# A change to a kernel

A Trainium2 kernel in raw Bass. Each change is traced through the code before it is run; then its result is given, and at the end why.

## The inputs

From the reference program:

~~~python
D_MODEL = 1024
BATCH = 1
SEQ = 256
DEPTH = 2
MLSTM_INNER = 2 * D_MODEL
MLSTM_HEADS = 4
MLSTM_HEAD_DIM = MLSTM_INNER // MLSTM_HEADS
MLSTM_CONV = 4
QKV_BLOCK = 4
MLSTM_CHUNK = 128
S5_GROUP = 16
S5_GROUPS = D_MODEL // S5_GROUP
S5_STATE = 64
S5_CHUNK = 128
DT_MIN = 0.001
DT_MAX = 0.1
D_FF = 2816
N_EXPERTS = 8
TOP_K = 2
N_EVEN = (DEPTH + 1) // 2
N_ODD = DEPTH // 2
DEEPNORM_ALPHA = (2 * DEPTH) ** 0.25
DEEPNORM_BETA = (8 * DEPTH) ** -0.25
LN_EPS = 1e-5
GRID_W = 64
CTX_LEN = 256
N_MIXERS = 3
EPS = 1e-6
ROPE_BASE = 10000.0
Q_BLOCK = 128
N_MOD = 6
MLA_HEADS = 8
MLA_NOPE = 128
MLA_ROPE = 64
MLA_V = 128
MLA_Q_RANK = 384
MLA_KV_RANK = 256
HG_HEADS = 8
HG_DK = D_MODEL // HG_HEADS
HG_DV = D_MODEL // HG_HEADS
HG_CHUNK = 64
DF_HEADS = 8
DF_DQK = D_MODEL // (2 * DF_HEADS)
DF_DV = 2 * DF_DQK
D_FF_2 = -(-(8 * D_MODEL) // (3 * 256)) * 256
N_MLA = (DEPTH + N_MIXERS - 1) // N_MIXERS
N_HG = (DEPTH + N_MIXERS - 2) // N_MIXERS
N_DF = DEPTH // N_MIXERS
def setup_inputs(seed=0):
    out = dict(first_inputs(seed))
    for name, value in second_inputs(seed + 1).items():
        if name != "x":
            out[name + "_2"] = value
    return out
def setup_inputs(seed=0):
    import zlib
    import numpy as np
    out = dict(_drawn_inputs(seed))
    spreads = {}
    factors = {'ada_b': 3.279,
     'ln_mix_g': 2.729,
     'ln_mix_b': 2.83,
     'ln_ffn_g': 2.924,
     'ln_ffn_b': 2.824,
     'mlstm_conv_b': 6.962,
     'mlstm_norm_w': 8.0,
     'mlstm_skip': 8.0,
     's5_lambda_re': 64.0,
     's5_lambda_im': 40.512,
     's5_b_re': 64.0,
     's5_b_im': 64.0,
     's5_c_re': 46.016,
     's5_c_im': 64.0,
     's5_log_dt': 55.424,
     's5_b_glu': 6.132,
     'norm1_w_2': 7.053,
     'norm2_w_2': 6.452,
     'mla_q_norm_w_2': 8.0,
     'mla_kv_norm_w_2': 8.0,
     'mla_qn_w_2': 8.0,
     'mla_qr_w_2': 8.0,
     'mla_kn_w_2': 8.0,
     'mla_kr_w_2': 8.0,
     'hg_o_norm_w_2': 27.082}
    for name, (base, spread) in spreads.items():
        noise = np.random.default_rng([zlib.crc32(name.encode()), seed]).standard_normal(out[name].shape)
        drawn = base * np.exp(spread * noise) if base else spread * noise
        out[name] = jnp.asarray(drawn.astype(out[name].dtype))
    for name, factor in factors.items():
        out[name] = (out[name] * factor).astype(out[name].dtype)
    return out
~~~

## The kernel

This version passes the check below. Parts that the changes do not touch are left out, as marked.

~~~python
from contextlib import ExitStack
import numpy as np
import concourse.bass as bass
from concourse import mybir
P = 128
F32 = mybir.dt.float32
ALU = mybir.AluOpType
ACT = mybir.ActivationFunctionType
AX = mybir.AxisListType
D = 1024
T = 256
DC = D // P
# ... lines 13 to 18 left out
DH = DI // NH
HC = DH // P
CONV = 4
FF = 2816
FC = FF // P
FSTEPS = FC // 2
NE = 8
SLOTS = 96
# ... lines 27 to 30 left out
AH = 8
# ... lines 32 to 34 left out
RING = 6
SLOT = 2048
NB = 4
BANK = 512
LEVELS = [1, 2, 4, 8, 16, 32, 64]
ADA_STAGES = {"a": (0, 6), "b": (6, 18), "c": (24, 24)}
def shape_constants():
    p = np.arange(P)
    parts = {}
    def put(name, a):
        full = np.zeros((P, a.shape[1]), np.float32)
# ... lines 46 to 56 left out
    put("before", np.tile((np.arange(NE)[None] < np.arange(NE)[:, None]).reshape(1, -1), (P, 1)))
# ... lines 58 to 79 left out
    where, at = {}, 0
# ... lines 81 to 84 left out
def reserve(counts):
    first, n = {}, 0
    for name, k in counts:
        first[name] = n
# ... lines 89 to 143 left out
            if k == 0 and h:
                seq.append(("O", h - 1, 0))
    return seq + [("O", AH - 1, 0)]
ATTN_SEQ = attention_sequence()
# ... lines 148 to 162 stand in the diff
    with ExitStack() as ctx:
        signals = {}
        def S(name):
            if name not in signals:
                signals[name] = ctx.enter_context(nc.semaphore(name))
            return signals[name]
        def sb(name, shape, scope=ctx):
            return scope.enter_context(nc.sbuf_tensor(name, shape, F32))
        loaded = [S(f"slot_loaded{i}") for i in range(RING)]
        tile_begun = S("tile_begun")
        bank_full = [S(f"bank_full{i}") for i in range(NB)]
        bank_out = [S(f"bank_out{i}") for i in range(NB)]
        psum = ctx.enter_context(nc.psum_tensor("psum", [P, 8, BANK], F32))
        ring = sb("ring", [P, RING, SLOT])
# ... lines 177 to 179 left out
        xT = sb("xT", [P, DC, T])
        mod = sb("mod", [P, 4, 48, 2])
# ... lines 182 to 194 left out
        ident, ones = c_("ident"), c_("ones")
# ... lines 196 to 201 left out
        def wait_tile(pe, t, it=None, per=0):
            more = sum(n for m, n in more_loads.items() if m <= t and m % RING == t % RING)
            pe.wait_ge(loaded[t % RING], val(16 * (t // RING + 1 + more), it, 16 * (per // RING)))
        def wait_free(pe, j, it=None, per=0):
            if it is not None or j // NB > 0:
                pe.wait_ge(bank_out[j % NB], val(j // NB, it, per // NB))
        def wait_full(eng, j, it=None, per=0):
            eng.wait_ge(bank_full[j % NB], val(j // NB + 1, it, per // NB))
        def full(ins, j):
            ins.then_inc(bank_full[j % NB], 1)
        def out_of(ins, j):
            ins.then_inc(bank_out[j % NB], 1)
        def wait_out(eng, j, it=None, per=0):
            eng.wait_ge(bank_out[j % NB], val(j // NB + 1, it, per // NB))
        def bank(j):
            return psum[:, j % NB, :]
# ... lines 218 to 275 left out
        act_in = sb("act_in", [P, DC, T])
        first = ctx.enter_context(ExitStack())
        xm = sb("xm", [P, IC, T + 4], first)
        zs = sb("zs", [P, IC, T], first)
        work = ExitStack()
# ... lines 281 to 288 left out
        earlier, slots = order_[:, 0], order_[:, 1]
# ... lines 290 to 309 left out
        ffn_bufs = {"ffn0": (hid, sil)}
        work = ExitStack()
# ... lines 312 to 331 left out
        def turn(k, p):
            return rot[:, :, k, bass.ds(p, 1), :].rearrange("p h o t -> p o h t").broadcast_to([P, 2, 2, SL // 2])
        def halves_of(a):
            return a.rearrange("p k (h t) -> p k h t", h=2)
        work = ExitStack()
# ... lines 337 to 363 left out
        ctxT = sb("ctxT", [P, DC, T], second)
        norm_gain = sb("norm_gain", [P, DC, 2], second)
        halves = (xT, ctxT)
        work = ExitStack()
# ... lines 368 to 402 left out
        work = ExitStack()
# ... lines 404 to 414 left out
        N_GATE_UP = 2 * FSTEPS
# ... lines 416 to 420 left out
        PRODUCT_AT = {1: (0, 0), 2: (0, 1), 5: (1, 0), 7: (1, 1), 3: (2, 0), 4: (2, 1), 6: (3, 0)}
        def product_bank(side, m):
            b, half = PRODUCT_AT[m]
# ... lines 424 to 426 left out
        def weight_quarters(n):
            tile = ring[:, (tile_of["ffn2"] + n) % RING]
# ... lines 429 to 431 left out
            kp = 2 if (n - N_GATE_UP) % 6 < 5 else 1
            v = tile[:, 0:kp * 1024].rearrange("p (k e q f s) -> p k e q f s", k=kp, e=2, q=2, f=2)
            return {(f, e): v[:, :, e, :, f] for f in range(2) for e in range(2)}
        def weight_sums(n):
            w4 = w_sums[:, n % 2]
            if n < N_GATE_UP:
                return [w4[:, i].rearrange("p (k s) -> p k s", s=P) for i in range(4)]
            kp = 2 if (n - N_GATE_UP) % 6 < 5 else 1
            return [w4[:, i, 0:kp * 256].rearrange("p (k q s) -> p k q s", k=kp, q=2) for i in range(4)]
        work = ExitStack()
# ... lines 442 to 457 left out
        def queries(h, a, b):
            at = h * T + a * P
            return span(ework2, at, [[2 * b, P // (2 * b)], [AH * T + b, 2], [1, b]])
        def att_blocks(g, cross):
            s, t = (1, 0) if cross else (0, 0)
            at = s * AH * T2 + 2 * g * T2 + T + t
            return span(lf, at, [[T2, 2], [(-1 if cross else 1) * AH * T2 + P, 2], [1, P]])
        z_x_sums = ework2.rearrange("p k h t -> p (k h t)").rearrange("p (i k t) -> p i k t", i=4, t=T)
        z_w_sums = itok.rearrange("p a d -> p (a d)").rearrange("p (n i s) -> p n i s", n=2, i=4)
        z_first, z_with_two, z_with_sixth = z_spare, act_in[:, 4:6], act_in[:, 6]
        def z_quarters(i):
            v = ring[:, (tile_of["hg_z"] + i) % RING].rearrange("p (e k f s) -> p e k f s", e=2, k=4, f=2)
            return {(f, e): v[:, e, :, f] for f in range(2) for e in range(2)}
        def z_sums(i):
            return [z_w_sums[:, i % 2, m].rearrange("p (k s) -> p k s", s=P) for m in range(4)]
# ... lines 473 to 481 stand in the diff
            return x.rearrange("p h (n t) -> p h n t", t=2 * b)[:, :, :, b:2 * b]
        out_tok = ework2.rearrange("p k h t -> p (k h t)")[:, 0:2 * D].rearrange("p (a d) -> p a d", a=2)
        block = ctx.enter_context(nc.Block())
        @block.sync
        def _(sp):
            def load(t, width, shape, src, it=None, per=0):
                if it is not None or t >= RING:
                    sp.wait_ge(tile_begun, val(t - RING + 2, it, per))
                dst = ring[:, t % RING, 0:width]
                for pattern, dims in shape:
                    dst = dst.rearrange(pattern, **dims)
                sp.dma_start(dst, src).then_inc(loaded[t % RING], 16)
            def load_cols(t, mat, n0, n, k0=0, kc=DC, it=None, per=0):
                src = mat[k0 * P:(k0 + kc) * P].rearrange("(c p) n -> p c n", p=P)[:, :, bass.ds(n0, n)]
                load(t, kc * n, [("p (c n) -> p c n", dict(c=kc))], src, it, per)
# ... lines 497 to 508 left out
            def ffn(t0, gate, up, down, steps=FSTEPS):
                def pair(t, s, it):
                    e = s // FSTEPS if steps > FSTEPS else 0
                    for i, mat in enumerate((gate, up)):
                        rows = mat[bass.ds(e * D, D)] if steps > FSTEPS else mat
                        load_cols(t + i, rows, (s % FSTEPS) * 256, 256, it=it, per=6)
                pair(t0, 0, None)
                def body(it, j):
                    s = step_of(it, j, 2)
                    t = t0 + 2 + 3 * j
                    pair(t, s + 1, it)
                    load_rows(t + 2, down, s * 256, it=it, per=6)
                repeat(sp, steps - 1, 2, body)
                load_rows(t0 + 3 * steps - 1, down, (steps - 1) * 256)
            def stage_prep():
                sp.dma_start(cst[:], const[:, 0:cst.shape[1]]).then_inc(S("params_in"), 16)
                sp.wait_ge(S("prow_zero"), 1)
                for dst, src in prow_dmas:
                    sp.dma_start(dst, src).then_inc(S("params_in"), 16)
                sp.dma_start(xtok[:], w["x"][0].rearrange("(a p) d -> p a d", p=P)).then_inc(S("x_in"), 16)
                for i, name in enumerate(("mlstm_wq", "mlstm_wk", "mlstm_wv")):
                    src = w[name][0].rearrange("(c n) i o -> (n i) c o", n=32)
                    sp.dma_start(qkv_small[:, i], src).then_inc(S("mlstm_small_in"), 16)
# ... lines 532 to 535 left out
            def stage_mlstm():
                t0 = tile_of["m_in"]
# ... lines 538 to 541 left out
                t0 = tile_of["m_out"]
# ... lines 543 to 547 left out
            def stage_s5():
# ... lines 549 to 552 left out
                t0, glu = tile_of["glu"], w["s5_w_glu"][0]
# ... lines 554 to 556 left out
            def stage_moe():
                w13, down = w["moe_w13"][0], w["moe_w2"][0]
                def gate_up_part(t, dst, q, i, g0, n):
                    e, c = chunk_at(q, g0)
                    src = w13[e, 2 * i * P:2 * (i + 1) * P].rearrange("(k p) (u n) -> p k u n", p=P, u=2)
                    for u in range(2):
                        sp.dma_start(dst[:, :, u, g0 * P:(g0 + n) * P], src[:, :, u, c * P:(c + n) * P]
                                     ).then_inc(loaded[t % RING], 16)
                for n, (kind, q, i) in enumerate(EXPERT_TILES):
# ... lines 566 to 570 left out
                    sp.wait_ge(tile_begun, t - RING + 2)
# ... lines 572 to 577 left out
            def stage_mla():
                sp.wait_ge(S("experts_done"), 1)
                sp.dma_start(ctx_tok, w["ctx_2"][0].rearrange("(a p) d -> p a d", p=P)).then_inc(S("ctx_in"), 16)
                mat, t = w["mla_w_in_2"][0], tile_of["mla_in"]
                load_cols(t, mat, 0, 256)
                load_cols(t + 1, mat, 256, 256)
                load_cols(t + 2, mat, 512, 192)
                mat, t = w["mla_w_uq_2"][0], tile_of["mla_uq"]
                for i in range(3):
                    load_cols(t + i, mat, 576 * i, 576 if i < 2 else 384, kc=QR // P)
                mat, t = w["mla_w_ukv_2"][0], tile_of["mla_ukv"]
                for i in range(2):
# ... lines 590 to 605 stand in the diff
                    load_cols(tile_of["hg_z"] + i, mat, D + 256 * i, 256)
                for i in range(4):
                    load_cols(tile_of["hg_q"] + i, mat, 256 * i, 256)
                for i in range(4):
                    load_cols(tile_of["hg_i"] + i, mat, 3 * D + 256 * i, 256)
                for i in range(4):
                    load_cols(tile_of["hg_g"] + i, mat, 4 * D + 256 * i, 256)
# ... lines 613 to 623 stand in the diff
            stage_prep()
            stage_ada0()
            stage_mlstm()
            stage_ffn0()
# ... lines 628 to 630 left out
            stage_ffn2()
# ... lines 632 to 635 left out
        def _(pe):
            def mm_pair(t, j, src, kc=DC, start=True, stop_=True, it=None, per_t=0, per_j=0, width=256, before=None):
# ... lines 638 to 640 left out
                for n in range(2):
                    for k in range(kc):
# ... lines 643 to 647 left out
                        if n == 0 and k == 0:
                            last.then_inc(tile_begun, 1)
# ... lines 650 to 655 left out
            def turn(j, srcs, rows=P):
                wait_free(pe, j)
                for i, src in enumerate(srcs):
                    n = src.shape[0]
                    m = src.free_size()
                    last = pe.transpose(bank(j)[0:m, i * P:i * P + n], src, ident[0:n, 0:n])
                full(last, j)
            def ada_columns(stage, s, n):
# ... lines 664 to 670 left out
                for m in range(4):
                    at = (4 * s + m) * n + (24 if stage == "b" else 0)
# ... lines 673 to 731 left out
            def ffn(name, steps, ready, before_last=None):
                hid = ffn_bufs[name][0]
                t0 = tile_of[name]
                mm_pair(t0, step_job(name, 0), lambda k: act_in[:, k], before=ready)
                mm_pair(t0 + 1, step_job(name, 0) + 1, lambda k: act_in[:, k])
                def down(t, i, last_step=False):
                    wait_tile(pe, t)
                    wait_out(pe, step_job(name, i) + 1)
                    for n in range(DC):
                        for k in range(2):
                            last = pe.matmul(psum[:, NB + n // 2, (n % 2) * T:(n % 2 + 1) * T],
                                             ring[:, t % RING, k * D + n * P:k * D + (n + 1) * P],
                                             hid[:, i % 2, k], start=i == 0 and k == 0 and n % 2 == 0,
                                             stop=last_step and k == 1,
                                             skip_group_check=True)
                            if n == 0 and k == 0:
                                last.then_inc(tile_begun, 1)
                        if last_step and n % 2:
                            last.then_inc(S(f"{name}_sum"), 1)
                    if not last_step:
                        last.then_inc(S(f"{name}_down"), 1)
# ... lines 753 to 1021 left out
                    def gate_up(t, q, i):
                        wait_tile(pe, t)
                        tile = ring[:, t % RING].rearrange("p (k u n) -> p k u n", k=2, u=2)
                        for r in range(3):
                            for k in range(2):
                                for g in range(4):
                                    at = chunk_at(q, g)[0] * SLOTS + 32 * r
                                    last = pe.matmul(psum[32 * g:32 * g + 32, r, 0:2 * P].rearrange("p (u n) -> p u n", u=2),
                                                     xe[:, 2 * i + k, at:at + 32], tile[:, k, :, g * P:(g + 1) * P],
                                                     start=i == 0 and k == 0, stop=i == 3 and k == 1, skip_group_check=True)
                                    if (r, k, g) == (0, 0, 0):
                                        last.then_inc(tile_begun, 1)
                            if i == 3:
                                last.then_inc(S("moe_round_full"), 1)
# ... lines 1036 to 1040 left out
                    def down(t, q, i):
                        wait_tile(pe, t)
                        pe.wait_ge(S("moe_hidden_turned"), q + 1)
                        for g in (2 * i, 2 * i + 1):
                            e, c = chunk_at(q, g)
                            if c == 0:
                                pe.wait_ge(*((S("moe_y_out"), e) if e else (S("scatterT_out"), 4)))
                            for r in range(3):
                                for b in range(4):
                                    a = (g % 2) * D + b * T
                                    last = pe.matmul(psum[32 * b:32 * b + 32, DOWN + r // 2, (r % 2) * T:(r % 2 + 1) * T],
                                                     q_hidT[:, q % 2, r, 32 * g:32 * g + 32], ring[:, t % RING, a:a + T],
                                                     start=c == 0 and r != 1, stop=c == FC - 1, skip_group_check=True)
                                    if (g % 2, r, b) == (0, 0, 0):
                                        last.then_inc(tile_begun, 1)
                            if c == FC - 1:
                                last.then_inc(S("moe_y_full"), 1)
# ... lines 1058 to 1262 left out
            def stage_ffn2():
                rms2(1, rms_sq2)
                t0 = tile_of["ffn2"]
# ... lines 1266 to 1293 left out
                def down(n):
# ... lines 1295 to 1298 left out
                    quarter, sums, kp = weight_quarters(n), weight_sums(n), 2 if kk < 5 else 1
                    operands = {1: (quarter[0, 0], lambda g: hid2[:, 2 * g, 0:T]),
# ... lines 1301 to 1310 left out
                    for at, (q, m) in enumerate(order):
# ... lines 1312 to 1320 left out
                        held, moving = operands[m]
                        for k in range(kp):
                            last = pe.matmul(product_bank(q, m), held[:, k, q], moving(2 * kk + k),
                                             start=kk == 0 and k == 0 and m in (1, 5, 3, 6), stop=kk == 5,
                                             skip_group_check=True)
# ... lines 1326 to 1336 left out
            def stage_hg():
                rms2(2, rms_sq_hg)
                def forget_tile(i):
# ... lines 1340 to 1342 left out
                    quarter, sums, side = z_quarters(i), z_sums(i), i % 2
                    operands = {1: (quarter[0, 0], lambda k: a2[:, k, 0:T]),
# ... lines 1345 to 1417 left out
                wait_out(pe, job_of["hg_wk"] + 7)
# ... lines 1419 to 1432 left out
                wait_out(pe, job_of["hg_state"] + 3)
                for h in range(AH):
# ... lines 1435 to 1438 left out
                    for d in range(2):
                        last = pe.matmul(o, state[:, d, h, T:T + P], (qf, qb)[d][:, h], start=False, stop=d == 1,
                                         skip_group_check=True)
# ... lines 1442 to 1452 left out
                pe.wait_ge(S("o_inverse_ready"), 1)
                for i in range(4):
                    j = job_of["hg_spread"] + i
                    wait_free(pe, j)
                    for n in range(4):
                        last = pe.matmul(bank(j)[:, n * P:(n + 1) * P],
                                         inverse_o[:, 4 * i + n:4 * i + n + 1].broadcast_to([P, P]), ident, start=True, stop=True)
                    full(last, j)
                for i in range(4):
                    mm_pair(tile_of["hg_o"] + i, job_of["hg_o"] + i, lambda k: ework[:, 1, k],
# ... lines 1463 to 1474 stand in the diff
            stage_ffn0()
            stage_s5()
            stage_moe()
            stage_mla()
            stage_ffn2()
# ... lines 1480 to 1483 left out
        def _(act):
# ... lines 1485 to 1497 left out
            def mod_rows_out(stage, s):
                act.wait_ge(tile_begun, tile_of[f"ada_{stage}"] + 2 * s + 2)
                act.activation(mod_rows, psum[:, 6, :], ACT.Copy).then_inc(S("mod_rows_out"), 1)
            def silu_steps(name, steps, between=None, before_last=None):
                sil = ffn_bufs[name][1]
                def body(it, i):
                    j = step_job(name, i)
                    wait_full(act, j, it, 4)
                    if it is not None or i >= 2:
                        wait_out(act, step_job(name, i - 2) + 1, it, 4)
                    out_of(act.activation(sil[:, i % 2].rearrange("p a t -> p (a t)"), bank(j), ACT.Silu), j)
                body(None, 0)
                body(None, 1)
                if between is not None:
                    between()
                after_two(act, steps - 1, 2, body)
                if before_last is not None:
                    before_last()
                body(None, steps - 1)
# ... lines 1517 to 1724 left out
            def stage_mla():
# ... lines 1726 to 1734 left out
                for kind, m, c in MLA_SEQ:
# ... lines 1736 to 1741 left out
                    elif kind == "P":
# ... lines 1743 to 1747 left out
                        at = c if n > 1 else h
# ... lines 1749 to 1754 left out
                for kind, h, k in ATTN_SEQ:
                    if kind == "S":
                        act.wait_ge(S("max_ready"), 3 * h + k + 1)
                        for a in range(1 if k < 2 else 2):
                            n = T2 if k < 2 else T
                            at = 2 * k + a
# ... lines 1761 to 1776 left out
            def stage_ffn2():
                rms2(1, rms_sq2, lambda c: wait_out(act, job_of["mla_o"] + c), (0, 1))
                rms2_ctx(1, 2, 24)
                def first_out(n):
                    if n >= 2:
                        act.wait_ge(S("quads_out"), n - 1)
                    act.wait_ge(S("first_full"), n + 1)
                    act.activation(first_prod[:, n % 2], product_bank(n % 2, 1), ACT.Copy).then_inc(S("first_out"), 1)
# ... lines 1785 to 1796 left out
            def stage_hg():
# ... lines 1798 to 1801 left out
                def first_out(i):
                    if i >= 2:
                        act.wait_ge(S("quads_out"), N_GATE_UP + i - 1)
                    act.wait_ge(S("first_full"), N_GATE_UP + i + 1)
                    act.activation(z_first[:, i % 2], product_bank(i % 2, 1), ACT.Copy).then_inc(S("first_out"), 1)
                def forget_out(i):
                    act.wait_ge(S("quads_out"), N_GATE_UP + i + 1)
                    act.activation(z_heads(kf, i), z_heads(lf, i), ACT.Sigmoid, scale=-1.0)
                    act.drain()
                    act.activation(z_heads(lf, i), z_heads(lf, i), ACT.Sigmoid).then_inc(S("gate_silu_ready"), 1)
# ... lines 1812 to 1830 left out
                def keys(lev):
# ... lines 1832 to 1837 left out
                    act.activation(hi_half(ek, b), hi_half(kf[:, 1, :, 0:T], b), ACT.Copy).then_inc(S("ek_ready"), 1)
# ... lines 1839 to 1843 left out
                for i in range(8):
                    j = job_of["hg_wk"] + i
                    wait_full(act, j)
                    out_of(act.activation(kf[:, i // 4, 2 * (i % 4):2 * (i % 4) + 2, 0:T],
                                          bank(j).rearrange("p (h t) -> p h t", h=2), ACT.Copy), j)
                for i in range(2, 4):
                    gates(i)
                for i in range(4):
                    act.wait_ge(S("o_full"), i + 1)
                    act.activation(ework[:, 0, 2 * i:2 * i + 2], psum[:, NB + i].rearrange("p (h t) -> p h t", h=2), ACT.Square
                                   ).then_inc(S("o_sq_ready"), 1)
# ... lines 1855 to 1866 stand in the diff
            stage_ffn0()
            stage_s5()
            stage_moe()
            stage_mla()
            stage_ffn2()
# ... lines 1872 to 1875 left out
        def _(dve):
# ... lines 1877 to 1931 left out
            def hidden_steps(name, steps, between=None):
                hid, sil = ffn_bufs[name]
                def body(it, i):
                    j = step_job(name, i) + 1
                    wait_out(dve, j - 1, it, 4)
                    wait_full(dve, j, it, 4)
                    if it is not None or i >= 2:
                        dve.wait_ge(S(f"{name}_down"), val(i - 1, it, 2))
                    up = bank(j).rearrange("p (a t) -> p a t", a=2)
                    out_of(dve.tensor_tensor(hid[:, i % 2], sil[:, i % 2], up, ALU.mult), j)
                body(None, 0)
                body(None, 1)
                if between is not None:
                    between()
                after_two(dve, steps - 1, 2, body)
                body(None, steps - 1)
# ... lines 1948 to 2392 left out
            def stage_ffn2():
# ... lines 2394 to 2397 left out
                dve.tensor_tensor(x_sums[:, 0], x12, x11, ALU.subtract).then_inc(S("x_sums_ready"), 1)
                dve.drain()
                dve.wait_ge(S("a2_ctx_ready"), 16)
                dve.tensor_tensor(x_sums[:, 1], x22, x_sums[:, 0], ALU.subtract).then_inc(S("x_sums_ready"), 1)
                dve.tensor_tensor(x12, x22, x12, ALU.subtract).then_inc(S("x_sums_ready"), 1)
                dve.drain()
                dve.tensor_tensor(x_sums[:, 2], x21, x_sums[:, 1], ALU.subtract).then_inc(S("x_sums_ready"), 1)
# ... lines 2405 to 2422 left out
                def down_quads(half, q):
                    full, c, dst = 8 * half + 4 * q, 4 * half + 2 * q, quads[:, q]
                    def to_residual(f, k):
                        at = (2 * f + k) * T
# ... lines 2427 to 2451 left out
            def stage_hg():
                rms2(2, 3, "norm1_w_21", 0, [a2[:, :, 0:T], a2[:, :, T:T2]])
                x11, x12, x21, x22 = a2[:, 0:4, 0:T], a2[:, 0:4, T:T2], a2[:, 4:8, 0:T], a2[:, 4:8, T:T2]
# ... lines 2455 to 2457 left out
                dve.tensor_tensor(t1, x12, x11, ALU.subtract).then_inc(S("x_sums_ready"), 1)
                dve.drain()
                dve.wait_ge(S("a2_ctx_ready"), 24)
                dve.tensor_tensor(t2, x22, t1, ALU.subtract).then_inc(S("x_sums_ready"), 1)
                dve.tensor_tensor(t3, x22, x12, ALU.subtract).then_inc(S("x_sums_ready"), 1)
                dve.drain()
                dve.tensor_tensor(t4, x21, t2, ALU.subtract).then_inc(S("x_sums_ready"), 1)
# ... lines 2465 to 2469 left out
                def join(i):
                    side, dst = i % 2, z_heads(lf, i)
                    dve.wait_ge(S("quads_full"), N_GATE_UP + 12 + i + 1)
                    dve.wait_ge(S("first_out"), N_GATE_UP + 4 + i + 1)
                    dve.tensor_tensor(dst[:, 0:T], z_first[:, side], product_bank(side, 2), ALU.add)
                    dve.tensor_tensor(z_with_sixth, z_first[:, side], product_bank(side, 6), ALU.add)
                    dve.drain()
                    dve.tensor_tensor(z_with_two, z_with_sixth[:, None, :].broadcast_to([P, 2, T]), two_products(side, 1), ALU.add)
                    dve.drain()
                    dve.tensor_tensor(dst[:, T:3 * T].rearrange("p (m t) -> p m t", t=T), z_with_two,
                                      two_products(side, 2), ALU.add)
                    dve.tensor_tensor(dst[:, 3 * T:4 * T], z_with_two[:, 1], product_bank(side, 5), ALU.add
                                      ).then_inc(S("quads_out"), 1)
                    dve.drain()
                def bound_forget(tile):
                    dve.wait_ge(S("gate_silu_ready"), FSTEPS + tile + 1)
# ... lines 2486 to 2555 left out
                wait_out(dve, job_of["hg_sums"])
                dve.reciprocal(inverse_o, inverse_o).then_inc(S("o_inverse_ready"), 1)
                for i in range(4):
                    j = job_of["hg_spread"] + i
                    wait_full(dve, j)
                    wait_out(dve, job_of["hg_g3"])
# ... lines 2562 to 2564 left out
                    dve.scalar_tensor_tensor(o, psum[:, NB + i].rearrange("p (h t) -> p h t", h=2), col("hg_o_norm_w_2"),
                                             o, ALU.mult, ALU.mult).then_inc(S("hg_o_ready"), 1)
                for i in range(4):
                    j = job_of["hg_o"] + i
                    wait_full(dve, j)
                    for n in range(2):
                        c = 2 * i + n
                        last = dve.scalar_tensor_tensor(xT[:, c], bank(j)[:, n * T:(n + 1) * T], mod[:, 3, 16 + c, 0:1],
                                                        xT[:, c], ALU.mult, ALU.add)
# ... lines 2574 to 2585 stand in the diff
            stage_ffn0()
            stage_s5()
            stage_moe()
            stage_mla()
            stage_ffn2()
# ... lines 2591 to 2593 left out
        def _(pool):
# ... lines 2595 to 2685 left out
                wait_tile(pool, tile_of["ffn2"] + n)
# ... lines 2687 to 2694 left out
                pool.tensor_tensor(s4, quarter[0, 1], s2, ALU.subtract).then_inc(S("w_sums_ready"), 1)
# ... lines 2696 to 2699 left out
            for i in range(FSTEPS):
# ... lines 2701 to 2708 left out
                if i < 8:
                    pool.drain()
                    pool.tensor_tensor(hid_t2(i), hid2[:, 2 * i + 1, T:T2], hid2[:, 2 * i, T:T2], ALU.subtract
                                       ).then_inc(S("hid_t_ready"), 1)
                if i == FSTEPS - 2:
                    pool.wait_ge(S("quads_full"), N_GATE_UP)
                    pool.tensor_tensor(hid_t4[:, 0:6], by_pair[:, 0:6, 1, 0:T], act_in[:, 0:6], ALU.subtract
                                       ).then_inc(S("hid_t_ready"), 1)
            form_weight_sums(N_GATE_UP + 1)
            pool.tensor_tensor(hid_t2_tail, by_pair[:, 8:, 1, T:T2], by_pair[:, 8:, 0, T:T2], ALU.subtract
                               ).then_inc(S("hid_t_ready"), 1)
            pool.drain()
            pool.tensor_tensor(hid_t4[:, 6:8], by_pair[:, 6:8, 1, 0:T], act_in[:, 6:8], ALU.subtract)
            pool.tensor_tensor(hid_t4[:, 8:], by_pair[:, 8:, 1, 0:T], hid_t2_tail, ALU.subtract
                               ).then_inc(S("hid_t_ready"), 1)
# ... lines 2724 to 2726 left out
            for i in range(8):
                wait_tile(pool, tile_of["hg_z"] + i)
                if i >= 2:
                    pool.wait_ge(S("quads_full"), N_GATE_UP + 12 + i - 1)
# ... lines 2731 to 2736 left out
                pool.tensor_tensor(s4, quarter[0, 1], s2, ALU.subtract).then_inc(S("w_sums_ready"), 1)
# ... lines 2738 to 2741 left out
            for lev in range(1, N_LEV):
# ... lines 2743 to 2750 left out
                pool.wait_ge(S("att_full"), 4 * lev + 4)
                pool.drain()
                pool.tensor_tensor(lo_half(qb, b), lo_half(qb, b), f_hi.broadcast_to(shape), ALU.mult
                                   ).then_inc(S("qb_ready"), 1)
# ... lines 2755 to 2760 stand in the diff
    nc = bacc.Bacc("TRN2", target_bir_lowering=False, num_devices=1)
    arrays, w = {}, {}
    for name, a in inputs.items():
        if name.startswith("df_"):
# ... lines 2765 to 2768 left out
    table, _ = shape_constants()
# ... lines 2770 to 2775 left out
~~~

## The check

Each version is built for the chip and then run in the instruction-level simulator with its race detector on. The run must end, and the outputs must be finite and agree with the reference within bounds. A version can fail by a data race, a semaphore race, a deadlock, NaN or inf, wrong values, a read of memory that it has not written, or a refusal by the build. The simulator fills memory that was never written with NaN and refuses most reads of bytes that still belong to an earlier tile.

## Change 1, to the kernel above

~~~diff
--- before.py
+++ after.py
@@ -148,15 +148,14 @@
 TILES = [("ada_a", 12), ("m_in", 16), ("ada_b", 36), ("m_out", 8), ("ffn0", 3 * FSTEPS), ("ada_c", 48), ("glu", 8),
          ("moe", 3 * FSTEPS * NE), ("mla_in", 3), ("mla_uq", 3), ("mla_ukv", 2), ("mla_o", 4),
          ("ffn2", 34), ("hg_z", 8), ("hg_q", 4), ("hg_i", 4), ("hg_g", 4), ("hg_o", 4),
-         ("ffn3", 3 * FSTEPS)]
+         ("ffn3", 34)]
 JOBS = [("params", 5), ("xT", 4), ("m_fold", 4), ("m_in", 16), ("m_qk", 16), ("m_fsel", 1),
         ("m_v", 8), ("m_cT", 1), ("m_rows", NH), ("m_head", 4 * NH),
         ("m_out", 4), ("ln0", 4), ("ffn0", 2 * FSTEPS - 2), ("s_bT", 4), ("ffn0_last", 2), ("s_cT", 4), ("ln1", 4),
         ("s_pair", NPAIR), ("glu", 8), ("ln2", 4), ("router", 1), ("u_tok", 4), ("places", 1), ("ctxT", 4), ("ln3", 4), ("rms0", 3),
         ("mla_seq", len(MLA_SEQ) - AH), ("mla_o", 8), ("rms1", 3),
         ("rms2", 3), ("hg_q", 4), ("hg_i", 8), ("hg_g0", 1),
-        ("hg_g1", 1), ("hg_wk", 8), ("hg_g2", 1), ("hg_state", 4), ("hg_g3", 1), ("hg_sums", 1), ("hg_spread", 4), ("hg_o", 4), ("rms3", 3),
-        ("ffn3", 2 * FSTEPS - 2), ("ffn3_last", 2), ("outT", 4)]
+        ("hg_g1", 1), ("hg_wk", 8), ("hg_g2", 1), ("hg_state", 4), ("hg_g3", 1), ("hg_sums", 1), ("hg_spread", 4), ("hg_o", 4), ("rms3", 3)]
 def build_program(nc, w, const, out):
     _, cols = shape_constants()
     tile_of, job_of = reserve(TILES), reserve(JOBS)
@@ -473,9 +472,41 @@
         def z_heads(x, i):
             return x[:, i // 4, 2 * (i % 4):2 * (i % 4) + 2].rearrange("p h t -> p (h t)")
         rms_sq3 = kf[:, 0].rearrange("p h t -> p (h t)")[:, 0:DC * T].rearrange("p (c t) -> p c t", t=T)
-        hid3 = ctxT[:, 0:4].rearrange("p (b a) t -> p b a t", a=2)
-        sil3 = ctxT[:, 4:8].rearrange("p (b a) t -> p b a t", a=2)
-        ffn_bufs["ffn3"] = (hid3, sil3)
+        work = ExitStack()
+        w_sums3 = sb("w_sums3", [P, 2, 4, 4 * P], work)
+        x_sums3 = sb("x_sums3", [P, 3, 4, P], work)
+        quads3 = sb("quads3", [P, 2, 4 * P], work)
+        first_prod3 = sb("first_prod3", [P, 2, P], work)
+        with_sixth3 = sb("with_sixth3", [P, P], work)
+        with_two3 = sb("with_two3", [P, 2, P], work)
+        sb("below_squares", [P, 896 + DC * T], work)
+        hid3 = sb("hid3", [P, FC, T], work)
+        sb("above_hidden", [P, 512], work)
+        hid_sums3 = sb("hid_sums3", [P, 3, FC // 2, P], work)
+        work.close()
+        QUADS_3, OUT_3, FIRST_FULL_3, FIRST_OUT_3 = N_GATE_UP + 12 + 8, N_GATE_UP + 8, N_GATE_UP + 8, N_GATE_UP + 4 + 8
+        SMALL_AT = {1: (0, 0), 2: (0, 1), 6: (0, 2), 5: (1, 0), 7: (1, 1), 3: (1, 2), 4: (1, 3)}
+        def gate_up_side3(n):
+            return 2 * ((n + 1 - (job_of["rms3"] + 2) % NB // 2) % 2)
+        def down_side3(half, q):
+            return (NB if half == 0 else 0) + 2 * q
+        def small_bank(side, m, n=1):
+            b, at = SMALL_AT[m]
+            return psum[:, side + b, at * P:(at + n) * P]
+        def weight_quarters3(n):
+            tile = ring[:, (tile_of["ffn3"] + n) % RING]
+            if n < N_GATE_UP:
+                v = tile.rearrange("p (e k f s) -> p e k f s", e=2, k=4, f=2)
+                return {(f, e): v[:, e, :, f] for f in range(2) for e in range(2)}
+            kp = 2 if (n - N_GATE_UP) % 6 < 5 else 1
+            v = tile[:, 0:kp * 1024].rearrange("p (k e q f s) -> p k e q f s", k=kp, e=2, q=2, f=2)
+            return {(f, e): v[:, :, e, :, f] for f in range(2) for e in range(2)}
+        def weight_sums3(n):
+            w4 = w_sums3[:, n % 2]
+            if n < N_GATE_UP:
+                return [w4[:, i].rearrange("p (k s) -> p k s", s=P) for i in range(4)]
+            kp = 2 if (n - N_GATE_UP) % 6 < 5 else 1
+            return [w4[:, i, 0:kp * 256].rearrange("p (k q s) -> p k q s", k=kp, q=2) for i in range(4)]
         def lo_half(x, b):
             return x.rearrange("p h (n t) -> p h n t", t=2 * b)[:, :, :, 0:b]
         def hi_half(x, b):
@@ -590,16 +621,17 @@
                     load_cols(t + i, mat, 1024 * i, 1024, kc=KVR // P)
                 for i in range(4):
                     load_cols(tile_of["mla_o"] + i, w["mla_w_o_2"][0], 256 * i, 256)
-            def stage_ffn2():
-                t0 = tile_of["ffn2"]
+            def by_quarters(t0, l):
                 def body(it, j):
                     s = step_of(it, j, 3)
-                    load_cols(t0 + 2 * j, w["ffn_w1_2"][0], s * 256, 256, it=it, per=6)
-                    load_cols(t0 + 2 * j + 1, w["ffn_w3_2"][0], s * 256, 256, it=it, per=6)
+                    load_cols(t0 + 2 * j, w["ffn_w1_2"][l], s * 256, 256, it=it, per=6)
+                    load_cols(t0 + 2 * j + 1, w["ffn_w3_2"][l], s * 256, 256, it=it, per=6)
                 repeat(sp, FSTEPS, 3, body)
                 for i in range(12):
                     k0 = 4 * (i % 6)
-                    load_cols(t0 + 22 + i, w["ffn_w2_2"][0], 512 * (i // 6), 512, k0=k0, kc=min(4, FC - k0))
+                    load_cols(t0 + 22 + i, w["ffn_w2_2"][l], 512 * (i // 6), 512, k0=k0, kc=min(4, FC - k0))
+            def stage_ffn2():
+                by_quarters(tile_of["ffn2"], 0)
             def stage_hg():
                 mat = w["hg_w_in_2"][0]
                 for i in range(8):
@@ -613,11 +645,11 @@
                 for i in range(4):
                     load_cols(tile_of["hg_o"] + i, w["hg_w_o_2"][0], 256 * i, 256)
             def stage_ffn3():
-                ffn(tile_of["ffn3"], w["ffn_w1_2"][1], w["ffn_w3_2"][1], w["ffn_w2_2"][1])
+                by_quarters(tile_of["ffn3"], 1)
             def stage_out():
                 for g in range(4):
                     c, a = g // 2, g % 2
-                    wait_out(sp, job_of["outT"] + g)
+                    sp.wait_ge(S("out_ready"), g + 1)
                     sp.dma_start(out[0][a * P:(a + 1) * P, c * BANK:(c + 1) * BANK], out_tok[:, a, c * BANK:(c + 1) * BANK]
                                  ).then_inc(S("out_written"), 16)
                 sp.wait_ge(S("out_written"), 64)
@@ -1463,12 +1495,75 @@
                             before=(lambda k: pe.wait_ge(S("hg_o_ready"), k // 2 + 1)) if i == 0 else None)
             def stage_ffn3():
                 rms2(3, rms_sq3, 2)
-                ffn("ffn3", FSTEPS, lambda k: pe.wait_ge(S("a2_lat_ready"), 24 + k + 1))
+                t0 = tile_of["ffn3"]
+                def gate_up(n):
+                    wait_tile(pe, t0 + n)
+                    if n == 1:
+                        wait_out(pe, job_of["rms3"] + 2)
+                    if n >= 2:
+                        pe.wait_ge(S("quads_out"), OUT_3 + n - 1)
+                    quarter, sums, side = weight_quarters3(n), weight_sums3(n), gate_up_side3(n)
+                    operands = {1: (quarter[0, 0], lambda k: act_in[:, k, 0:P]),
+                                2: (quarter[0, 1], lambda k: act_in[:, 4 + k, 0:P]),
+                                3: (sums[3], lambda k: act_in[:, 4 + k, P:T]),
+                                5: (sums[0], lambda k: x_sums3[:, 0, k]),
+                                6: (sums[1], lambda k: x_sums3[:, 1, k]),
+                                7: (sums[2], lambda k: act_in[:, k, P:T]),
+                                4: (quarter[1, 1], lambda k: x_sums3[:, 2, k])}
+                    for m, (held, moving) in operands.items():
+                        if m == 3:
+                            pe.wait_ge(S("w_sums_ready"), QUADS_3 + n + 1)
+                        if n == 0 and m in (5, 6, 7, 4):
+                            pe.wait_ge(S("x_sums_ready"), 8 + {5: 1, 6: 2, 7: 3, 4: 4}[m])
+                        for k in range(4):
+                            if n == 0 and m in (1, 2):
+                                pe.wait_ge(S("a2_lat_ready"), 24 + (0 if m == 1 else 4) + k + 1)
+                            last = pe.matmul(small_bank(side, m), held[:, k], moving(k), start=k == 0, stop=k == 3)
+                            if m == 1 and k == 0:
+                                last.then_inc(tile_begun, 1)
+                        if m == 2:
+                            last.then_inc(S("first_full"), 1)
+                    last.then_inc(S("quads_full"), 1)
+                def down(n):
+                    half, kk = divmod(n - N_GATE_UP, 6)
+                    wait_tile(pe, t0 + n)
+                    if half == 0:
+                        pe.wait_ge(S("hid_t_ready"), 11 + min(2 * kk + 2, FC // 2))
+                    elif kk == 0:
+                        pe.wait_ge(S("quads_out"), OUT_3 + N_GATE_UP)
+                    quarter, sums, kp = weight_quarters3(n), weight_sums3(n), 2 if kk < 5 else 1
+                    operands = {1: (quarter[0, 0], lambda g: hid3[:, 2 * g, 0:P]),
+                                2: (quarter[0, 1], lambda g: hid3[:, 2 * g + 1, 0:P]),
+                                6: (sums[1], lambda g: hid_sums3[:, 1, g]),
+                                5: (sums[0], lambda g: hid3[:, 2 * g, P:T]),
+                                7: (sums[2], lambda g: hid_sums3[:, 0, g]),
+                                3: (sums[3], lambda g: hid3[:, 2 * g + 1, P:T]),
+                                4: (quarter[1, 1], lambda g: hid_sums3[:, 2, g])}
+                    for q in range(2):
+                        for m, (held, moving) in operands.items():
+                            if q == 0 and m == 6:
+                                pe.wait_ge(S("w_sums_ready"), QUADS_3 + n + 1)
+                            for k in range(kp):
+                                last = pe.matmul(small_bank(down_side3(half, q), m), held[:, k, q], moving(2 * kk + k),
+                                                 start=kk == 0 and k == 0 and m in (1, 5), stop=kk == 5 and k == kp - 1,
+                                                 skip_group_check=True)
+                                if q == 0 and m == 1 and k == 0:
+                                    last.then_inc(tile_begun, 1)
+                            if kk == 5 and m in (2, 6, 7, 4):
+                                last.then_inc(S("down_full"), 1)
+                            if q == 1 and m == (3 if kk == 5 else 4):
+                                last.then_inc(S("quads_full"), 1)
+                for n in range(N_GATE_UP):
+                    gate_up(n)
+                for n in range(N_GATE_UP, N_GATE_UP + 12):
+                    down(n)
             def stage_out():
                 for g in range(4):
                     c0, a = 4 * (g // 2), g % 2
                     pe.wait_ge(S("x_final"), 4 + c0)
-                    turn(job_of["outT"] + g, [xT[:, c0 + c, a * P:(a + 1) * P] for c in range(4)])
+                    for i in range(4):
+                        last = pe.transpose(psum[:, NB + g, i * P:(i + 1) * P], xT[:, c0 + i, a * P:(a + 1) * P], ident)
+                    last.then_inc(S("out_turned"), 1)
             stage_prep()
             stage_ada0()
             stage_mlstm()
@@ -1855,12 +1950,28 @@
                 root(job_of["hg_sums"], inverse_o, bank(job_of["hg_sums"])[:, 0:2 * AH], P, rms_eps)
             def stage_ffn3():
                 rms2(3, rms_sq3, lambda c: wait_out(act, job_of["hg_o"] + c // 2), (0,), 2)
-                silu_steps("ffn3", FSTEPS)
+                def first_out(n):
+                    if n >= 2:
+                        act.wait_ge(S("quads_out"), OUT_3 + n - 1)
+                    act.wait_ge(S("first_full"), FIRST_FULL_3 + n + 1)
+                    act.activation(first_prod3[:, n % 2], small_bank(gate_up_side3(n), 1), ACT.Copy).then_inc(S("first_out"), 1)
+                for i in range(FSTEPS):
+                    first_out(2 * i)
+                    first_out(2 * i + 1)
+                    act.wait_ge(S("quads_out"), OUT_3 + 2 * i + 1)
+                    act.activation(quads3[:, i % 2], quads3[:, i % 2], ACT.Silu).then_inc(S("gate_silu_ready"), 1)
+                act.wait_ge(S("quads_out"), OUT_3 + N_GATE_UP)
+                for half in range(2):
+                    for q in range(2):
+                        if half:
+                            act.wait_ge(S("down_out"), 4 + q + 1)
+                        act.wait_ge(S("down_full"), 16 + 8 * half + 4 * q + 1)
+                        act.activation(first_prod3[:, q], small_bank(down_side3(half, q), 1), ACT.Copy).then_inc(S("first_out"), 1)
             def stage_out():
                 for g in range(4):
-                    j = job_of["outT"] + g
-                    wait_full(act, j)
-                    out_of(act.activation(out_tok[:, g % 2, (g // 2) * BANK:(g // 2 + 1) * BANK], bank(j), ACT.Copy), j)
+                    act.wait_ge(S("out_turned"), g + 1)
+                    act.activation(out_tok[:, g % 2, (g // 2) * BANK:(g // 2 + 1) * BANK], psum[:, NB + g], ACT.Copy
+                                   ).then_inc(S("out_ready"), 1)
             stage_prep()
             stage_ada0()
             stage_mlstm()
@@ -2574,12 +2685,63 @@
                     out_of(last, j)
             def stage_ffn3():
                 rms2(3, 3, "norm2_w_21", 24, [act_in[:]])
-                hidden_steps("ffn3", FSTEPS)
-                for c in range(DC):
-                    if c % 2 == 0:
-                        dve.wait_ge(S("ffn3_sum"), c // 2 + 1)
-                    dve.scalar_tensor_tensor(xT[:, c], psum[:, NB + c // 2, (c % 2) * T:(c % 2 + 1) * T],
-                                             mod[:, 3, 40 + c, 0:1], xT[:, c], ALU.mult, ALU.add).then_inc(S("x_final"), 1)
+                x11, x12, x21, x22 = act_in[:, 0:4, 0:P], act_in[:, 0:4, P:T], act_in[:, 4:8, 0:P], act_in[:, 4:8, P:T]
+                dve.drain()
+                dve.tensor_tensor(x_sums3[:, 0], x12, x11, ALU.subtract).then_inc(S("x_sums_ready"), 1)
+                dve.drain()
+                dve.tensor_tensor(x_sums3[:, 1], x22, x_sums3[:, 0], ALU.subtract).then_inc(S("x_sums_ready"), 1)
+                dve.tensor_tensor(x12, x22, x12, ALU.subtract).then_inc(S("x_sums_ready"), 1)
+                dve.drain()
+                dve.tensor_tensor(x_sums3[:, 2], x21, x_sums3[:, 1], ALU.subtract).then_inc(S("x_sums_ready"), 1)
+                def join(dst, first, side):
+                    dve.tensor_tensor(dst[:, 0:P], first, small_bank(side, 2), ALU.add)
+                    yield
+                    dve.tensor_tensor(with_sixth3[:], first, small_bank(side, 6), ALU.add)
+                    dve.drain()
+                    yield
+                    dve.tensor_tensor(with_two3[:], with_sixth3[:, None, :].broadcast_to([P, 2, P]),
+                                      small_bank(side, 5, 2).rearrange("p (m t) -> p m t", t=P), ALU.add)
+                    dve.drain()
+                    dve.tensor_tensor(dst[:, 3 * P:4 * P], with_two3[:, 1], small_bank(side, 5), ALU.add)
+                    yield
+                    yield dve.tensor_tensor(dst[:, P:3 * P].rearrange("p (m t) -> p m t", t=P), with_two3[:],
+                                            small_bank(side, 3, 2).rearrange("p (m t) -> p m t", t=P), ALU.add)
+                def gate_up_quads(n):
+                    i = n // 2
+                    dst = hid3[:, 2 * i:2 * i + 2].rearrange("p c t -> p (c t)") if n % 2 else quads3[:, i % 2]
+                    dve.wait_ge(S("quads_full"), QUADS_3 + n + 1)
+                    dve.wait_ge(S("first_out"), FIRST_OUT_3 + n + 1)
+                    *_, last = join(dst, first_prod3[:, n % 2], gate_up_side3(n))
+                    last.then_inc(S("quads_out"), 1)
+                    dve.drain()
+                    if n % 2 == 0:
+                        return
+                    dve.wait_ge(S("gate_silu_ready"), FSTEPS + 8 + i + 1)
+                    dve.tensor_tensor(dst, dst, quads3[:, i % 2], ALU.mult)
+                    h11, h12, h21, h22 = (dst[:, k * P:(k + 1) * P] for k in range(4))
+                    dve.drain()
+                    dve.tensor_tensor(hid_sums3[:, 0, i], h22, h12, ALU.subtract)
+                    dve.tensor_tensor(h12, h12, h11, ALU.subtract)
+                    dve.drain()
+                    dve.tensor_tensor(hid_sums3[:, 1, i], h22, h12, ALU.subtract)
+                    dve.drain()
+                    dve.tensor_tensor(hid_sums3[:, 2, i], h21, hid_sums3[:, 1, i], ALU.subtract).then_inc(S("hid_t_ready"), 1)
+                def down_quads(half, q):
+                    full, c, dst, side = 16 + 8 * half + 4 * q, 4 * half + 2 * q, quads3[:, q], down_side3(half, q)
+                    dve.wait_ge(S("first_out"), FIRST_OUT_3 + N_GATE_UP + 2 * half + q + 1)
+                    for part, last in enumerate(join(dst, first_prod3[:, q], side)):
+                        if part < 3:
+                            dve.wait_ge(S("down_full"), full + 2 + part)
+                    last.then_inc(S("down_out"), 1)
+                    dve.drain()
+                    for f in range(2):
+                        dve.scalar_tensor_tensor(xT[:, c + f], dst[:, 2 * f * P:2 * (f + 1) * P], mod[:, 3, 40 + c + f, 0:1],
+                                                 xT[:, c + f], ALU.mult, ALU.add).then_inc(S("x_final"), 1)
+                for n in range(N_GATE_UP):
+                    gate_up_quads(n)
+                for half in range(2):
+                    for q in range(2):
+                        down_quads(half, q)
             stage_prep()
             stage_ada0()
             stage_mlstm()
@@ -2755,6 +2917,18 @@
                 if lev < N_LEV - 1:
                     pool.drain()
                     pool.tensor_tensor(f_lo, f_lo, f_hi, ALU.mult)
+            pool.wait_ge(S("o_inverse_ready"), 1)
+            for n in range(N_GATE_UP + 12):
+                wait_tile(pool, tile_of["ffn3"] + n)
+                if n >= 2:
+                    pool.wait_ge(S("quads_full"), QUADS_3 + n - 1)
+                quarter, (s1, s2, s3, s4) = weight_quarters3(n), weight_sums3(n)
+                pool.tensor_tensor(s1, quarter[1, 0], quarter[1, 1], ALU.add)
+                pool.tensor_tensor(s3, quarter[0, 0], quarter[1, 0], ALU.subtract)
+                pool.drain()
+                pool.tensor_tensor(s2, s1, quarter[0, 0], ALU.subtract)
+                pool.drain()
+                pool.tensor_tensor(s4, quarter[0, 1], s2, ALU.subtract).then_inc(S("w_sums_ready"), 1)
 def kernel(**inputs):
     import concourse.bacc as bacc
     from concourse.bass_utils import run_bass_kernel_spmd
~~~

### Trace

**Step 1. Hunks in order.**
- TILES: `ffn3` becomes 34 tiles. JOBS: `ffn3`, `ffn3_last` and `outT` go; `rms3` is now last.
- Buffers: `w_sums3`, `x_sums3`, `quads3`, `first_prod3`, `with_sixth3`, `with_two3`, `hid3`, `hid_sums3` and two spacers. Seven products of 128 columns go into two banks (`SMALL_AT`).
- Sync: `by_quarters(t0, l)` serves both layers; output waits on `out_ready`.
- PE: new `gate_up` and `down`; output transposes go to banks 4 to 7.
- ACT: first-product copies, Silu in `quads3`, output copies.
- DVE: operand sums, `join`, hidden sums, residual.
- Pool: weight sums for 34 tiles.

**Step 2. Do the tiles arrive and retire correctly?**
There are 22 gate/up loads and 12 down loads, 34 in all. Down has `k0=4*(i%6)`, `kc=min(4, FC-k0)`; i%6=5 gives k0=20 and two chunks, matching `kp=1`. A load of t waits for `tile_begun` at t-6+2, so tile t-5 has begun. Pool also reads the ring, but PE waits for `w_sums_ready` inside each tile, so Pool's reads precede the release.

**Step 3. Is the algebra right?**
Pool forms s1=A21+A22, s3=A11-A21, s2=s1-A11 and s4=A12-s2. DVE forms T1=x12-x11, T2=x22-T1, T3=x22-x12 and x21-T2. The pairs (5: s1,T1), (6: s2,T2), (7: s3,T3), (3: s4,x22) and (4: A22,x21-T2) match them. `join` gives P1+P2; P1+P6 plus P5 or P7; then P3 and P4; and the last quadrant from P1+P6+P7+P5. The sign of the fourth operand is reversed and it is added, which agrees. T3 overwrites x12 in `act_in`, and no product reads raw x12.
For the hidden layer, `hid_sums3[:,0]` reads h12 before `h12 = h12-h11`, and drains separate the dependent reads. The values are right.

**Step 4. Do the semaphore bases agree?**
- `x_sums_ready`: four each from ffn2 (three printed, one by the base 8) and hg; the new waits are 9 to 12.
- `quads_full` and `w_sums_ready`: 22+12+8=42. `quads_out`: 30. `first_full`: 30. `first_out`: 22+4+8=34.
- `hid_t_ready`: the printed Pool increments are 8+1+1+1=11. Down kk=0 waits for 13, kk=4 for 21, kk=5 for 22.
- `down_full`: 16 earlier, then four per (half, q); the last DVE wait is 16+8+4+4=32.
- `gate_silu_ready`: 11+8, then i+1.
Some ffn2 producers are in left-out lines; the printed hg waits use the same totals. No mismatch is seen.

**Step 5. Can the loops block?**
Pool runs two tiles ahead. PE tile 2 needs join 0; join 0 needs tile 0 and ACT copy 0. ACT's Silu for i=0 needs join 0; join 1 needs copy 1, issued before that Silu. DVE's multiply then needs the Silu. Of DVE's work, half 0 of down needs only hidden pairs; half 1 needs 22 joins, already behind the last hidden pair. At kk=5 `quads_full` rides on m=3, after the last use of weight sums, and m=4 carries `down_full`. No cycle appears.

**Step 6. Accumulation bits.**
Gate/up products start and stop one after another, so a later start in a bank spoils no open sum. In down, starts are only on m=1 and m=5, each the first in its bank at kk=0, k=0. The Trainium skill's PSUM page states that the other disjoint columns then find clear bits and overwrite. This closes.

**Step 7. Are banks free at entry?**
`gate_up_side3(0)` picks the half without the last rms job; tile 1 takes the other half after `wait_out(pe, job_of["rms3"] + 2)`. The earlier rms jobs feed `a2_lat_ready`, awaited by tile 0. Half 0 of down uses banks 4 to 7, last holding the attention outputs consumed before `hg_o_ready`. Half 1 uses 0 to 3 after all joins. Output transposes wait for `x_final`, so half 0 is read. Free at entry.

**Step 8. Does an engine read a bank while PE still writes it?**
`SMALL_AT` puts m=1, 2 and 6 in one bank, and m=5, 7, 3 and 4 in the next. In `gate_up`, `first_full` comes after m=2. ACT then reads m=1 while PE goes on through 3 and 5 to 6. Nothing makes m=6 wait for `first_out`; eight intervening matmuls only make the overlap unlikely.

In `down` the order is 1, 2, 6, 5, 7, 3, 4. Take half 1, q=0, kk=5. `down_full` reaches 25 after m=2, which releases ACT's copy of m=1 from bank 0, column 0. PE's next instruction is m=6, to bank 0 columns 256 to 383, with no wait: the `w_sums_ready` wait was met before these products, or at latest concerns Pool, not ACT. For q=1 there is no wait at all before m=6. Later, `down_full` after m=7 releases DVE to read `small_bank(side, 5, 2)` in bank 1, while PE writes m=3 and m=4 into bank 1.

For half 0 ACT first waits for all joins, so it may arrive later, but PE is still not ordered behind it. The columns are disjoint, so values are not overwritten. The PSUM page of the Trainium skill, however, says two engines on one bank and quadrant collide even at different columns, without arbitration, and that guarding must be per bank. All these accesses span all four quadrants. In the printed `ffn`, the `_sum` increment follows both halves of a bank, which respects that rule; here it does not hold.

**Step 9. SBUF placement.**
The new block sums to 82432 bytes over storage whose earlier layout is left out. Pool's first write of `w_sums3` waits for `o_inverse_ready`; what lay there cannot be read from the printed lines. `first_prod3` reuse is ordered by `quads_out` and `down_out`, `quads3` reuse by `gate_silu_ready` and DVE's drains.

**Step 10. Output path.**
`x_final` rises by two per `down_quads` in chunk order, so 4 and 8 match halves 0 and 1. `out_turned` and `out_ready` step by one, and banks 4 to 7 are distinct per g. This closes.

**Step 11. Weighing.**
Values, counts and progress hold. The fault is the same-bank access of step 8: possible in `gate_up`, and close to certain in time at kk=5 of down, with no semaphore ordering it. The forecast is a PSUM bank conflict. The doubt is whether the detector compares banks or only bytes; by bytes alone, the version would pass so far as the lines show.

Verdict before the run: it fails with a data race (chance of passing: 46 in 100).

### Result

The version failed with a data race.

~~~text
PsumBankConflict: PSUM bank conflict (core 0): PE WRITE(psum) and the earlier Activation READ(psum) both use PSUM bank 2, partitions 0-31, and nothing orders them: the earlier instruction is Activation instruction #883 and engine PE is only synchronized with Activation instructions through #882.
Prior Instruction I-21771 : ACT Activation wait:S[first_full]>=31 out=[dt.float32@first_prod3_set:[[256, 128], [1, 128]]] in=[dt.float32@psum_set+1024:[[4096, 128], [1, 128]], 0, 1, 0] func=ActivationFunctionType.Copy  update:S[first_out]++1
Current Instruction I-18912 :  PE Matmult wait:S[x_sums_ready]>=10 out=[dt.float32@psum_set+1280:[[4096, 128], [1, 128]]] in=[dt.float32@x_sums3_set+512:[[1536, 128], [1, 128]], dt.float32@w_sums3_set+512:[[4096, 128], [1, 128]]] start_tensor_calc=True stop_tensor_calc=False tile_size=(128, 128) tile_position=(0, 0) 
~~~

## Trying a fix

Step 8 found this fault. In the message, Activation #883, waiting for `first_full`>=31, reads m=1 in bank 2, while PE's `x_sums_ready`>=10 matmul writes m=6 there. Both banks need release only after their last product, in `gate_up` and in `down`.

~~~diff
--- before.py
+++ after.py
@@ -1522,5 +1522,5 @@
                             if m == 1 and k == 0:
                                 last.then_inc(tile_begun, 1)
-                        if m == 2:
+                        if m == 6:
                             last.then_inc(S("first_full"), 1)
                     last.then_inc(S("quads_full"), 1)
@@ -1966,5 +1966,5 @@
                         if half:
                             act.wait_ge(S("down_out"), 4 + q + 1)
-                        act.wait_ge(S("down_full"), 16 + 8 * half + 4 * q + 1)
+                        act.wait_ge(S("down_full"), 16 + 8 * half + 4 * q + 2)
                         act.activation(first_prod3[:, q], small_bank(down_side3(half, q), 1), ACT.Copy).then_inc(S("first_out"), 1)
             def stage_out():
@@ -2732,5 +2732,5 @@
                     for part, last in enumerate(join(dst, first_prod3[:, q], side)):
                         if part < 3:
-                            dve.wait_ge(S("down_full"), full + 2 + part)
+                            dve.wait_ge(S("down_full"), full + (4 if part else 2))
                     last.then_inc(S("down_out"), 1)
                     dve.drain()
~~~

After m=6 PE writes only the second bank of the side, so the copy of m=1 is alone in the first. In `down`, the copy now waits for m=6, and DVE enters the second bank only after m=4. Increment totals stay the same, and PE needs no copy within a tile, so no cycle arises. The remaining risk is the reuse of SBUF storage whose layout is left out, or a conflict that the first one hid. Chance of passing: 84 in 100.

The patched version passed the check.

The run confirms that the checker accepts the new order; the patched version was not run on a chip. The patch cures the fault: each reader enters a bank only after PE's last product there. It gives up Activation's copy beside products 3 and 5 of `gate_up`, and DVE's first reads of the second bank beside 3 and 4 of `down`. Making PE wait before product 6 for Activation's copy of product 1 would order that pair too; this was not tried, and no hunk was tested alone.

## Why change 1 failed

The rule is the one on the PSUM page of the Trainium skill: two engines on one bank and quadrant collide even at different columns, without arbitration. On a chip, accesses that overlap in time could therefore raise a collision error and give wrong data; the version was not run there.

Before the change, `silu_steps` and `hidden_steps` read a gate or up bank only after `wait_full` on its job, which likely counts a whole bank, since the end of `mm_pair` is left out.

The trace in hindsight. The forecast was right, and step 8 decided it: it names product 6 in `gate_up` written while ACT copies product 1. Its emphasis on kk=5 of `down` was not what was met first; the message shows tile 0 of `gate_up`. The twins in `down` were not reached in the failing run; the patched version removes them too.

Step 4 is false in "three printed, one by the base 8": all four ffn2 increments of `x_sums_ready` are printed. Step 8 is loose where it says "with no wait" of m=6 at q=0: the `w_sums_ready` wait that it goes on to name stands between 2 and 6, and the printed lines do not show that it was met before these products. It does not order PE behind Activation's copy, so the finding stands.

The result settles step 11's doubt: for these two engines in PSUM the detector compares banks, not bytes. Steps 4, 7 and 9 rested partly on left-out lines.

To carry over. When several matmul products are packed into one PSUM bank, check, for each read by another engine, every write to that bank in the same quadrants, not just the write of the columns read: each must either be complete before the read starts or wait until the read is complete.
